# A change to a kernel

A Trainium2 kernel in raw Bass. Each change is traced through the code before it is run; then its result is given, and at the end why.

## The inputs

From the reference program:

~~~python
D_MODEL = 1024
BATCH = 1
SEQ = 1024
DEPTH = 1
CONV_WIDTH = D_MODEL // 2
CONV_K = 3
N_HEADS = 4
HEAD_DIM = D_MODEL // 16
V_DIM = 2 * HEAD_DIM
ATTN_WIDTH = N_HEADS * V_DIM
N_BRANCH = 2
D_FF = 4 * D_MODEL
Q_BLOCK = 128
EPS = 1e-6
IN_WIDTH = 3 * CONV_WIDTH + 3 * ATTN_WIDTH + N_BRANCH * D_MODEL
kernel_name = "hybrid_shortconv_diffattn_alibi_encoder"
_drawn_inputs = setup_inputs
def setup_inputs(seed: int = 0) -> dict:
    key = jax.random.key(seed)
    ks = jax.random.split(key, 12)
    f32 = jnp.float32
    n = lambda k, shp: jax.random.normal(k, shp, dtype=f32)
    return {
        "x": n(ks[0], (BATCH, SEQ, D_MODEL)),
        "w_in": n(ks[1], (DEPTH, D_MODEL, IN_WIDTH)) * D_MODEL ** -0.5,
        "b_gate": 0.01 * n(ks[2], (DEPTH, N_BRANCH, D_MODEL)),
        "conv_w": n(ks[3], (DEPTH, CONV_K, CONV_WIDTH)) * CONV_K ** -0.5,
        "w_conv_out": n(ks[4], (DEPTH, CONV_WIDTH, D_MODEL)) * CONV_WIDTH ** -0.5,
        "lambda_qk": 0.1 * n(ks[5], (DEPTH, 4, HEAD_DIM)),
        "subln_g": 1.0 + 0.02 * n(ks[6], (DEPTH, V_DIM)),
        "w_attn_out": n(ks[7], (DEPTH, ATTN_WIDTH, D_MODEL)) * ATTN_WIDTH ** -0.5,
        "w_o": n(ks[8], (DEPTH, D_MODEL, D_MODEL)) * D_MODEL ** -0.5,
        "norm_g": 1.0 + 0.02 * n(ks[9], (DEPTH, 4, D_MODEL)),
        "w_ff1": n(ks[10], (DEPTH, D_MODEL, D_FF)) * D_MODEL ** -0.5,
        "w_ff2": n(ks[11], (DEPTH, D_FF, D_MODEL)) * D_FF ** -0.5,
    }
def setup_inputs(seed=0):
    import zlib
    import numpy as np
    out = dict(_drawn_inputs(seed))
    spreads = {}
    factors = {'b_gate': 8.0, 'subln_g': 5.575}
    for name, (base, spread) in spreads.items():
        noise = np.random.default_rng([zlib.crc32(name.encode()), seed]).standard_normal(out[name].shape)
        drawn = base * np.exp(spread * noise) if base else spread * noise
        out[name] = __import__('jax').numpy.asarray(drawn.astype(out[name].dtype))
    for name, factor in factors.items():
        out[name] = (out[name] * factor).astype(out[name].dtype)
    return out
~~~

## The kernel

This version passes the check below. Parts that the changes do not touch are left out, as marked.

~~~python
from contextlib import ExitStack
import concourse.bass as bass
from concourse import mybir
ALU = mybir.AluOpType
ACT = mybir.ActivationFunctionType
F32 = mybir.dt.float32
F32R = mybir.dt.float32r
P = 128
D = 1024
S = 1024
KT = D // P
TT = S // P
HALF = 512
NH = S // HALF
CONV_K = 3
CT = D // 2 // P
HEADS = 4
HD = D // 16
QB = S // P
FF = 4 * D
FFC = 4
# ... lines 22 to 24 left out
SCALE = HD ** -0.5
SLOPES = [2.0 ** (-8.0 * (h + 1) / HEADS) for h in range(HEADS)]
RING = 2
PAR_G = 0
PAR_B = PAR_G + 4 * KT
PAR_C = PAR_B + 2 * KT
PAR_S = PAR_C + CONV_K * CT
NPAR = PAR_S + 1
COL_H, COL_B, COL_C = 0, CT * P, 2 * CT * P
COL_Q = 3 * CT * P
# ... lines 35 to 59 stand in the diff
          w_ff1, w_ff2, out):
    ctx = ExitStack()
    def sb(name, shape, dt=F32, scope=None):
        return (scope or ctx).enter_context(nc.sbuf_tensor(name, shape, dt))
    def sem(name):
        return ctx.enter_context(nc.semaphore(name))
    with ctx:
        act_hl = [sb("act_hi", [P, KT, S], F32R), sb("act_lo", [P, KT, S], F32R)]
        w_raw = [sb(f"w_raw{s}", [P, KT, P]) for s in range(RING)]
        w_hl = [[sb(f"w_hi{s}", [P, KT, P], F32R), sb(f"w_lo{s}", [P, KT, P], F32R)] for s in range(RING)]
# ... lines 70 to 79 stand in the diff
        weight2, eps, spare, maxima = small[:, 6:7], small[:, 7:8], small[:, 8:9], small[:, 10:12]
        dots, dot_exp, lam_diff = small[:, 12:14], small[:, 14:16], small[:, 16:17]
        with ExitStack() as scope:
            z = sb("z", [P, CT, S], scope=scope)
            o = sb("o", [P, HEADS, S], scope=scope)
            with ExitStack() as loop_scope:
                table = sb("alibi", [P, 2 * S - P], scope=loop_scope)
# ... lines 87 to 111 stand in the diff
        acc = sb("acc", [P, KT, S])
# ... lines 113 to 119 stand in the diff
        ost = [sb(f"ost{s}", [P, D]) for s in range(2)]
        psum = ctx.enter_context(nc.psum_tensor("psum", [P, 8, HALF], F32))
        SB, TBK = 2, 6
        gates = nc.dram_tensor("gates_scratch", [2, KT, P, S], F32, kind="Internal").ap()
        x_landed = [sem(f"x_landed{t}") for t in range(TT)]
        par_landed = sem("par_landed")
        setup = sem("setup")
        vec_setup = sem("vector_setup")
        par_t = sem("par_transposed")
# ... lines 129 to 135 stand in the diff
        xt_done = sem("x_transposed")
        u_hi = sem("u_hi")
        u_ready = sem("u_ready")
        w_landed = [sem(f"w_landed{s}") for s in range(RING)]
        w_hi = sem("w_hi_ready")
        w_split = sem("w_split")
        proj_done = sem("proj_done")
        qk_hi = sem("qk_hi")
        qk_ready = sem("qk_ready")
# ... lines 145 to 148 left out
        z_ready = sem("z_ready")
        bias_ready = sem("gate_bias_ready")
        gate_ready = sem("gate_ready")
        gate_stored = [sem(f"gate_stored{s}") for s in range(2)]
        tb_done = sem("tb_done")
        tb_hi = sem("tb_hi")
        tb_free = sem("tb_free")
        s_done = sem("scores_done")
        s_read = sem("scores_read")
        table_ready = sem("alibi_scaled")
        max_ready = sem("max_ready")
        exp_done = sem("exp_done")
        combine = sem("combine_steps")
        a_ready = sem("a_ready")
# ... lines 163 to 171 stand in the diff
        gate_landed = [sem(f"gate_landed{s}") for s in range(2)]
        br_done = sem("branches_done")
# ... lines 174 to 202 left out
        stored = [sem(f"stored{s}") for s in range(2)]
        x_tiles = x.rearrange("b (t p) d -> p (b t) d", p=P)
# ... lines 205 to 219 stand in the diff
                eng.wait_ge(semaphore, value)
# ... lines 221 to 256 stand in the diff
            with sp.Fori(0, KT // RING) as i:
                for j in range(RING):
                    load(i * RING + (P_WO + j), j, (w_raw[j][:], w_o_t[:, :, bass.ds(i * (RING * P) + j * P, P)]))
            sp.wait_ge(br_done, 4 * KT)
            for t in range(TT):
                sp.dma_start(x2[:, t], x_tiles[:, t]).then_inc(x2_landed, 16)
            with sp.Fori(0, CHUNKS) as i:
                for j in range(FFC):
                    load(i * FF_PANELS + (P_FF + j), j % RING,
                         (w_raw[j % RING][:], w1_t[:, :, bass.ds(i * (FFC * P) + j * P, P)]))
                for j in range(KT // 2):
                    slot = (FFC + j) % RING
# ... lines 269 to 277 left out
        def _(pool):
# ... lines 279 to 290 left out
            with pool.Fori(0, KT) as i:
                for h in range(NH):
                    pool.wait_ge(msq_ready, i * NH + (h + 1))
                    pool.wait_ge(msq_added, i * NH + (h + NH - 1))
                    nc.gpsimd.tensor_tensor(ssq[h][:], ssq[h][:], fsq[h][:], ALU.add).then_inc(msq_added, 1)
# ... lines 296 to 298 left out
        def _(pe):
            pe.sem_inc(m_ready, 2)
            pe.sem_inc(f_ready, 2)
            def product(bank, stat, moving, kts):
                terms = [(kt, a, b) for kt in kts for a, b in PASSES]
                for t, (kt, a, b) in enumerate(terms):
                    mm = nc.tensor.matmul(bank, stat(a, kt), moving(b, kt), start=(t == 0),
# ... lines 306 to 333 stand in the diff
                            pe.wait_ge(qk_ready, i * 4 + (3 + h))
                        elif kind == "h":
                            pe.wait_ge(vt_ready, i * 2 + (1 + h))
                        elif kind == "c":
# ... lines 338 to 367 stand in the diff
                            mm = nc.tensor.transpose(psum[:, TBK + k // 4, (k % 4) * P:(k % 4 + 1) * P],
                                                     src[:, k * P:(k + 1) * P], ident[:])
                        mm.then_inc(tb_done, 1)
                    elif kind == "AV":
# ... lines 372 to 393 stand in the diff
                    for h in range(NH):
                        for br in range(2):
                            pe.wait_ge(br_read, i * (4 * RING) + (4 * j + 2 * h + br + 1))
                            src = (z_hl, o_hl)[br]
                            product(psum[:, 2 * h + br], lambda a, kt: w_hl[j][a][:, CT * br + kt],
                                    lambda b, kt: src[b][:, kt, half_cols[h]], range(CT)).then_inc(br_done, 1)
            pe.wait_ge(br_read, 4 * KT + 4)
            pe.wait_ge(merged_ready, NH * KT)
            with pe.Fori(0, KT // RING) as i:
                for j in range(RING):
                    pe.wait_ge(w_split, i * RING + (P_WO + j + 1))
# ... lines 405 to 460 left out
            for t in range(TT):
                if t % 4 == 0:
                    pe.wait_ge(y_ready, KT * (t // 4 + 1))
                wait(pe, ost_ready[t % 2], 2 * (t // 2))
                for kt in range(KT):
                    mm = nc.tensor.transpose(psum[:, 2 * (t % 2) + kt // 4, (kt % 4) * P:(kt % 4 + 1) * P],
                                             m[:, kt, t * P:(t + 1) * P], ident[:])
# ... lines 468 to 473 stand in the diff
            def squares(n, src):
                wait(act, sq_summed, n - 1)
                nc.scalar.activation(fsq[n % 2][:], src, ACT.Square).then_inc(sq_ready, 1)
            act.wait_ge(dots_ready, 2)
# ... lines 478 to 511 stand in the diff
                                                 ).then_inc(h_ready, 1)
# ... lines 513 to 527 stand in the diff
                            nc.scalar.activation(e[c][:], e[c][:], ACT.Exp, scale=SCALE, bias=neg_max[:, c:c + 1],
                                                 accum_out=exp_sum[:, c:c + 1]).then_inc(exp_done, 1)
                    elif kind in ("VT", "T"):
# ... lines 531 to 561 stand in the diff
                    split_hi(i * RING + (P_BR + j + 1), (j + 1) % RING, i + (P_BR + j + 1) // RING)
            with act.Fori(0, KT // RING) as i:
                for j in range(RING):
                    for h in range(NH):
# ... lines 566 to 568 left out
                        nc.scalar.activation(fsq[h][:], psum[:, h], ACT.Square).then_inc(msq_ready, 1)
# ... lines 570 to 623 left out
        def _(dve):
            vec = nc.vector
            def lo_part(dst_hl, idx, src, semaphore, gain=None):
                hi, lo = dst_hl[0][idx].bitcast(F32), dst_hl[1][idx]
                if gain is None:
                    return vec.tensor_tensor(lo, src, hi, ALU.subtract).then_inc(semaphore, 1)
                return vec.scalar_tensor_tensor(out=lo, in0=src, scalar=gain, in1=hi, op0=ALU.mult,
                                                op1=ALU.subtract).then_inc(semaphore, 1)
            def split_lo(panel, slot):
                dve.wait_ge(w_hi, panel + 1)
                vec.tensor_tensor(w_hl[slot][1][:], w_raw[slot][:], w_hl[slot][0][:].bitcast(F32), ALU.subtract
                                  ).then_inc(w_split, 1)
            vec.memset(eps, EPS).then_inc(vec_setup, 1)
            dve.wait_ge(par_landed, 16 * 5)
            for c in range(2):
                wait(dve, dots_ready, c)
                vec.tensor_tensor_reduce(out=lq_junk[:], in0=lqk[:, 2 * c], in1=lqk[:, 2 * c + 1], scale=1.0,
                                         scalar=0.0, op0=ALU.mult, op1=ALU.add, accum_out=dots[:, c:c + 1]
                                         ).then_inc(dots_ready, 1)
# ... lines 643 to 655 stand in the diff
                dve.wait_ge(row_rstd, h + 1)
# ... lines 657 to 691 stand in the diff
                                    if tap == 0:
                                        dve.wait_ge(c_ready, i * 2 + 2)
                                        vec.tensor_scalar(one(z, i), win, wc, None, ALU.mult).then_inc(taps, 1)
                                    else:
                                        dve.wait_ge(taps, i * CONV_K + tap)
# ... lines 697 to 708 stand in the diff
                                              ).then_inc(table_ready, 1)
                        if n == 0:
                            dve.wait_ge(table_ready, i + 1)
                        dve.wait_ge(s_done, i * QB + (n + 1))
                        vec.memset(spare, 0.0)
                        start = S - P - P * n
                        for c in range(2):
                            ins = vec.tensor_tensor_reduce(
                                out=e[c][:], in0=psum[:, SB + 2 * c:SB + 2 * c + 2].rearrange("p b c -> p (b c)"),
                                in1=table[:, start:start + S], scale=1.0, scalar=-3.0e38, op0=ALU.add, op1=ALU.max,
                                accum_out=maxima[:, c:c + 1])
# ... lines 720 to 722 left out
                    elif kind == "C":
# ... lines 724 to 727 left out
                        vec.tensor_scalar(weight2, recip[:, 1:2], neg_lam, None, ALU.mult).then_inc(combine, 1)
                        dve.wait_ge(combine, blk * 3 + 2)
                        vec.tensor_scalar(e[1][:], e[1][:], weight2, None, ALU.mult).then_inc(combine, 1)
                        dve.wait_ge(combine, blk * 3 + 3)
                        vec.scalar_tensor_tensor(out=e[0][:], in0=e[0][:], scalar=recip[:, 0:1], in1=e[1][:],
                                                 op0=ALU.mult, op1=ALU.add).then_inc(a_ready, 1)
                    elif kind in ("VT", "T"):
                        dve.wait_ge(tb_hi, i * (QB + 1) + {"VT": 1, "T": 2 + n if n < 7 else 0}[kind])
                        if kind == "VT":
                            lo_part(v_hl, slice(None), tb_tiles, tb_free)
                        else:
                            lo_part(at_hl, (slice(None), slice(None), slice((n % 4) * P, (n % 4 + 1) * P)), tb_tiles,
                                    tb_free)
                    elif kind == "AV":
# ... lines 742 to 763 stand in the diff
                        n = NH * j + h
                        for br in range(2):
# ... lines 766 to 768 left out
                            vec.scalar_tensor_tensor(out=prod[br][:], in0=gate_in[h][:, br], scalar=1.0,
                                                     in1=psum[:, 2 * h + br], op0=ALU.add, op1=ALU.mult
# ... lines 771 to 873 left out
~~~

## The check

Each version is built for the chip and then run in the instruction-level simulator with its race detector on. The run must end, and the outputs must be finite and agree with the reference within bounds. A version can fail by a data race, a semaphore race, a deadlock, NaN or inf, wrong values, a read of memory that it has not written, or a refusal by the build. The simulator fills memory that was never written with NaN and refuses most reads of bytes that still belong to an earlier tile.

## Change 1, to the kernel above

~~~diff
--- before.py
+++ after.py
@@ -35,25 +35,35 @@
 COL_K = COL_Q + HEADS * P
 COL_V = COL_K + HEADS * P
 COL_G = COL_V + HEADS * P
-OPENING = [("q", 0), ("q", 1), ("k", 0), ("k", 1)]
-OPENING_WITH_TAIL = [("q", 0), ("C", 7), ("q", 1), ("T", 7), ("k", 0), ("AV", 1), ("k", 1)]
-REST = [("v", 0), ("v", 1), ("S", 0), ("M", 0), ("h", 0), ("C", 0), ("VT", 0), ("S", 1), ("h", 1), ("T", 0),
-        ("M", 1), ("c", 0), ("C", 1), ("S", 2), ("c", 1), ("T", 1), ("M", 2), ("b", 0), ("C", 2), ("S", 3),
-        ("b", 1), ("T", 2), ("M", 3), ("g", 0), ("C", 3), ("S", 4), ("g", 1), ("T", 3), ("M", 4), ("g", 2),
-        ("AV", 0), ("C", 4), ("S", 5), ("g", 3), ("T", 4), ("M", 5), ("g", 4), ("C", 5), ("S", 6), ("g", 5),
-        ("T", 5), ("M", 6), ("g", 6), ("C", 6), ("S", 7), ("g", 7), ("T", 6), ("M", 7)]
-TAIL = [("C", 7), ("T", 7), ("AV", 1)]
+TURN = [("q", 0), ("C", 7), ("q", 1), ("T", 7), ("k", 0), ("AV", 1), ("k", 1), ("v", 0), ("O", 1), ("v", 1),
+        ("S", 0), ("h", 0), ("VT", 0), ("M", 0), ("h", 1), ("C", 0), ("S", 1), ("c", 0), ("T", 0), ("M", 1),
+        ("c", 1), ("C", 1), ("S", 2), ("b", 0), ("T", 1), ("M", 2), ("b", 1), ("C", 2), ("S", 3), ("g", 0),
+        ("T", 2), ("M", 3), ("g", 1), ("C", 3), ("S", 4), ("T", 3), ("M", 4), ("g", 2), ("C", 4), ("AV", 0), ("S", 5),
+        ("T", 4), ("M", 5), ("g", 3), ("C", 5), ("O", 0), ("S", 6), ("T", 5), ("M", 6), ("C", 6), ("S", 7), ("T", 6),
+        ("M", 7)]
+FROM_LAST_HEAD = [("C", 7), ("T", 7), ("AV", 1), ("O", 1)]
+FIRST_TURN = [x for x in TURN if x not in FROM_LAST_HEAD]
+AFTER = [[("g", 0), ("C", 7), ("g", 1), ("T", 7), ("g", 2), ("AV", 1), ("ZS", 0), ("ZS", 1), ("g", 3), ("O", 1)],
+         [("ZS", 2), ("ZS", 3), ("g", 0), ("OS", 0), ("OS", 1), ("g", 1), ("OS", 2), ("OS", 3), ("g", 2), ("g", 3)]]
 PANELS = ["q", "k", "v", "h", "c", "b", "g"]
-HEAD_PANELS = 10
+GATE_PANELS = 2
+HEAD_PANELS = len(PANELS) - 1 + GATE_PANELS
 HEAD_UNITS = 2 * HEAD_PANELS
-TB_USES = 11
-TB = {("VT", 0): 0, ("AV", 0): 5, ("AV", 1): 10}
-TB.update({("T", t): 1 + t + (t > 3) for t in range(QB)})
+GATE_TURNS = 2 * KT // GATE_PANELS
+TB = {x: n for n, x in enumerate([x for x in FIRST_TURN if x[0] in ("VT", "T", "AV", "O")]
+                                 + [x for x in FROM_LAST_HEAD if x[0] != "C"])}
+TB_USES = len(TB)
 PASSES = ((0, 0), (0, 1), (1, 0))
-def unit_of(kind, n):
-    return 2 * PANELS.index(kind) + n
+def unit_of(i, kind, n, after=False):
+    if after:
+        return i * (2 * GATE_PANELS) + (2 * HEADS * (len(PANELS) - 1) + n)
+    return i * HEAD_UNITS + (2 * PANELS.index(kind) + n)
+def panel_of(i, kind, n, after=False, ahead=0):
+    per, first = (GATE_PANELS, HEADS * (len(PANELS) - 1)) if after else (HEAD_PANELS, PANELS.index(kind))
+    j = first + n // 2 + ahead
+    return i * per + j, j % RING, i * (per // RING) + j // RING
 def tb_use(i, kind, n):
-    return i * TB_USES + (TB[kind, n] - (TB_USES if (kind, n) in (("T", 7), ("AV", 1)) else 0))
+    return (i - ((kind, n) in FROM_LAST_HEAD)) * TB_USES + TB[kind, n]
 def one(ap, i):
     return ap[:, bass.ds(i, 1)].rearrange("p o c -> p (o c)")
 def build(nc, x, w_in, b_gate, conv_w, w_conv_out, lambda_qk, subln_g, w_attn_out, w_o, norm_g,
@@ -70,10 +80,11 @@
         ident = sb("ident", [P, P])
         ones = sb("ones", [P, P])
         par = sb("par", [P, NPAR + 2])
-        bhalf = sb("bhalf", [P, 2 * KT])
-        gate_bias = sb("gate_bias", [P, 4])
+        gate_bias = sb("gate_bias", [P, GATE_PANELS])
         stats = sb("stats", [P, 2 * TT])
         small = sb("small", [P, 20])
+        staging = [sb(f"staging{s}", [P, HALF]) for s in range(2)]
+        dev = sb("dev", [P, HALF])
         neg_lam = par[:, NPAR:NPAR + 1]
         sub_gain = par[:, NPAR + 1:NPAR + 2]
         neg_max, exp_sum, recip = small[:, 0:2], small[:, 2:4], small[:, 4:6]
@@ -87,25 +98,23 @@
                 inner = sb("inner", [P, S + 2], scope=loop_scope)
                 with ExitStack() as s1:
                     xn = sb("xn", [P, TT, D], scope=s1)
-                    xsq = sb("xsq", [P, D], scope=s1)
+                    xsq = [sb(f"xsq{s}", [P, D], scope=s1) for s in range(2)]
                     par_rows = sb("par_rows", [NPAR, P], scope=s1)
                     lqk = sb("lqk", [P, 4, HD], scope=s1)
                     lq_junk = sb("lq_junk", [P, HD], scope=s1)
                 with ExitStack() as s2:
-                    q_hl = [sb("q_hi", [P, S], F32R, s2), sb("q_lo", [P, S], F32R, s2)]
-                    k_hl = [sb("k_hi", [P, S], F32R, s2), sb("k_lo", [P, S], F32R, s2)]
-                    vt = sb("vt", [P, S], scope=s2)
+                    q_st = [sb(f"q_stack{c}", [P, S], F32R, s2) for c in range(2)]
+                    k_st = [sb(f"k_stack{c}", [P, S], F32R, s2) for c in range(2)]
+                    k_lo = sb("k_lo", [P, S], F32R, s2)
                     v_hl = [sb("v_hi", [P, TT, P], F32R, s2), sb("v_lo", [P, TT, P], F32R, s2)]
                     e = [sb(f"e{c}", [P, S], scope=s2) for c in range(2)]
+                    vt = e[1]
                     at_hl = [sb("at_hi", [P, TT, HALF], F32R, s2), sb("at_lo", [P, TT, HALF], F32R, s2)]
-                    gate_out = [sb(f"gate_out{s}", [P, HALF], scope=s2) for s in range(2)]
             with ExitStack() as s3:
                 z_hl = [sb("z_hi", [P, CT, S], F32R, s3), sb("z_lo", [P, CT, S], F32R, s3)]
                 o_hl = [sb("o_hi", [P, HEADS, S], F32R, s3), sb("o_lo", [P, HEADS, S], F32R, s3)]
                 gate_in = [sb(f"gate_in{s}", [P, 2, HALF], scope=s3) for s in range(2)]
                 prod = [sb(f"prod{s}", [P, HALF], scope=s3) for s in range(3)]
-                osq = [sb(f"osq{s}", [P, HALF], scope=s3) for s in range(2)]
-                odev = sb("odev", [P, HALF], scope=s3)
         m = sb("m", [P, KT, S])
         with ExitStack() as s4:
             x2 = sb("x2", [P, TT, D], scope=s4)
@@ -113,7 +122,6 @@
         relu = [sb(f"relu{s}", [P, HALF]) for s in range(2)]
         fsq = [sb(f"fsq{s}", [P, HALF]) for s in range(2)]
         ssq = [sb(f"ssq{s}", [P, HALF]) for s in range(2)]
-        dev = sb("dev", [P, HALF])
         rstd = sb("rstd", [P, HALF])
         with ExitStack() as s5:
             f_hl = [sb("f_hi", [P, FFC, S], F32R, s5), sb("f_lo", [P, FFC, S], F32R, s5)]
@@ -129,7 +137,7 @@
         par_ready = sem("par_ready")
         dots_ready = sem("lambda_dots_ready")
         dot_exp_ready = sem("lambda_exp_ready")
-        row_sums = sem("row_sums")
+        row_sums = [sem(f"row_sums{s}") for s in range(2)]
         row_dev = sem("row_deviations")
         row_rstd = sem("row_rstd")
         xn_ready = sem("x_normed")
@@ -163,9 +171,7 @@
         zhi_ready = sem("z_hi_ready")
         zlo_ready = sem("z_lo_ready")
         osq_ready = sem("o_squares_ready")
-        osum_done = sem("o_sums_done")
         odev_ready = sem("o_deviations_ready")
-        orstd_ready = sem("o_rstd_ready")
         o_scaled = sem("o_scaled")
         ohi_ready = sem("o_hi_ready")
         olo_ready = sem("o_lo_ready")
@@ -205,15 +211,17 @@
         out_tiles = out.rearrange("b (t p) d -> p (b t) d", p=P)
         w_in_t, w_co_t, w_ao_t, w_o_t, w1_t, w2_t = (
             w.rearrange("l (k p) n -> p (l k) n", p=P) for w in (w_in, w_conv_out, w_attn_out, w_o, w_ff1, w_ff2))
-        P_BR = HEADS * HEAD_PANELS
+        P_BR = HEADS * (len(PANELS) - 1) + 2 * KT
         P_WO = P_BR + KT
         P_FF = P_WO + KT
         FF_PANELS = FFC + KT // 2
         P_END = P_FF + CHUNKS * FF_PANELS
-        O_UNITS = HEADS * NH
+        GATE_UNITS = 2 * GATE_PANELS
         FF1_UNITS, FF2_UNITS = NH * FFC, NH * KT
         FF_UNITS = FF1_UNITS + FF2_UNITS
         tb_tiles = psum[:, TBK:TBK + 2].rearrange("p b (k c) -> p (b k) c", c=P)
+        own = [slice(c * HD, (c + 1) * HD) for c in range(2)]
+        other = [own[1], own[0]]
         half_cols = [slice(h * HALF, (h + 1) * HALF) for h in range(NH)]
         def wait(eng, semaphore, value):
             if not isinstance(value, int) or value > 0:
@@ -221,36 +229,35 @@
         block = ctx.enter_context(nc.Block())
         @block.sync
         def _(sp):
-            for t in range(TT):
-                sp.dma_start(xn[:, t], x_tiles[:, t]).then_inc(x_landed[t], 16)
-                if t == 0:
-                    for src, a, b in ((norm_g, PAR_G, PAR_B), (b_gate, PAR_B, PAR_C), (conv_w, PAR_C, PAR_S)):
-                        sp.dma_start(par_rows[a:b, :], src.rearrange("l n (k c) -> (l n k) c", c=P)
-                                     ).then_inc(par_landed, 16)
-                    sp.dma_start(par_rows[PAR_S:NPAR, :], subln_g).then_inc(par_landed, 16)
-                    sp.dma_start(lqk[:].rearrange("p n c -> p (n c)"),
-                                 lambda_qk.rearrange("l n c -> l (n c)").to_broadcast([P, 4 * HD])
-                                 ).then_inc(par_landed, 16)
             def load(panel, slot, *pairs):
                 wait(sp, w_split, panel - (RING - 1))
                 for dst, src in pairs:
                     sp.dma_start(dst, src).then_inc(w_landed[slot], 32 // len(pairs))
-            def head_panels(i):
-                columns = [(COL_Q, 1), (COL_K, 1), (COL_V, 1), (COL_H, 1), (COL_C, 1), (COL_B, 1)]
-                columns += [(COL_G + g * P, 4) for g in range(4)]
-                for j, (col, stride) in enumerate(columns):
-                    load(i * HEAD_PANELS + j, j % RING,
-                         (w_raw[j % RING][:], w_in_t.rearrange("p k (b c) -> p k b c", c=P)
-                          [:, :, bass.ds(i * stride + col // P, 1)].rearrange("p k b c -> p k (b c)")))
-            head_panels(0)
+            def w_in_panel(panel, slot, column):
+                load(panel, slot, (w_raw[slot][:], w_in_t.rearrange("p k (b c) -> p k b c", c=P)
+                                   [:, :, bass.ds(column, 1)].rearrange("p k b c -> p k (b c)")))
+            def head_panels(i, js):
+                columns = [i + col // P for col in (COL_Q, COL_K, COL_V, COL_H, COL_C, COL_B)]
+                columns += [i * GATE_PANELS + (COL_G // P + g) for g in range(GATE_PANELS)]
+                for j in js:
+                    w_in_panel(i * HEAD_PANELS + j, j % RING, columns[j])
+            for h in range(NH):
+                for t in range(h * TT // NH, (h + 1) * TT // NH):
+                    sp.dma_start(xn[:, t], x_tiles[:, t]).then_inc(x_landed[t], 16)
+                head_panels(0, [h])
+            head_panels(0, range(NH, HEAD_PANELS))
             with sp.Fori(1, HEADS) as i:
-                head_panels(i)
+                head_panels(i, range(HEAD_PANELS))
+            with sp.Fori(HEADS, GATE_TURNS) as i:
+                for g in range(GATE_PANELS):
+                    w_in_panel(i * GATE_PANELS + (P_BR - 2 * KT + g), g % RING, i * GATE_PANELS + (COL_G // P + g))
             with sp.Fori(0, KT // RING) as i:
                 for j in range(RING):
                     cols = bass.ds(i * (RING * P) + j * P, P)
                     load(i * RING + (P_BR + j), j, (w_raw[j][:, 0:CT], w_co_t[:, :, cols]),
                          (w_raw[j][:, CT:KT], w_ao_t[:, :, cols]))
                     for h in range(NH):
+                        sp.wait_ge(gate_stored[h], i * (16 * RING) + 16 * (KT + j + 1))
                         sp.wait_ge(br_read, i * (4 * RING) + 4 * j + 2 * h + 2)
                         sp.dma_start(gate_in[h][:], gates[:, bass.ds(i * RING + j, 1), :, half_cols[h]]
                                      .rearrange("b o p c -> p (b o) c")).then_inc(gate_landed[h], 16)
@@ -306,28 +313,26 @@
                                           stop=(t == len(terms) - 1))
                 return mm
             pe.wait_ge(par_landed, 16 * 5)
-            pe.wait_ge(setup, 5)
+            pe.wait_ge(setup, 3)
             nc.tensor.transpose(psum[:, 7, 0:NPAR], par_rows[:], ident[0:NPAR, 0:NPAR]).then_inc(par_t, 1)
-            for h in range(NH):
+            def turn_x(h):
                 pe.wait_ge(xn_ready, (h + 1) * (TT // NH))
                 for kt in range(KT):
                     n = h * KT + kt
                     wait(pe, u_ready, n - 3)
                     for t in range(4):
-                        mm = nc.tensor.transpose(psum[:, n % 4, t * P:(t + 1) * P],
+                        mm = nc.tensor.transpose(psum[:, SB + n % 4, t * P:(t + 1) * P],
                                                  xn[:, 4 * h + t, kt * P:(kt + 1) * P], ident[:])
                     mm.then_inc(xt_done, 1)
-            pe.wait_ge(u_ready, NH * KT)
-            def walk(i, steps):
+            def walk(i, steps, after=False):
                 for kind, n in steps:
                     if kind in PANELS:
-                        u = unit_of(kind, n)
-                        j, h = u // 2, u % 2
-                        slot = j % RING
+                        h = n % NH
+                        panel, slot, _ = panel_of(i, kind, n, after)
                         if h == 0:
-                            pe.wait_ge(w_split, i * HEAD_PANELS + (j + 1))
+                            pe.wait_ge(w_split, panel + 1)
                         if kind == "q":
-                            wait(pe, gate_ready, i * 8 - (1 - h))
+                            wait(pe, gate_ready, i * GATE_UNITS - (1 - h))
                         elif kind == "k":
                             pe.wait_ge(qk_ready, i * 4 + (1 + h))
                         elif kind == "v":
@@ -338,30 +343,32 @@
                             pe.wait_ge(h_ready, i * 2 + (1 + h))
                         elif kind == "b":
                             pe.wait_ge(c_ready, i * 2 + (1 + h))
-                        elif n < 2:
+                        elif n < 2 and not after:
                             pe.wait_ge(z_ready, i * 2 + (1 + h))
                         else:
-                            pe.wait_ge(gate_ready, i * 8 + (n - 1))
+                            pe.wait_ge(gate_ready, i * GATE_UNITS + (n - 1))
                         product(psum[:, h], lambda a, kt: w_hl[slot][a][:, kt],
                                 lambda b, kt: act_hl[b][:, kt, half_cols[h]], range(KT)).then_inc(proj_done, 1)
                     elif kind == "S":
                         if n == 0:
                             pe.wait_ge(qk_ready, i * 4 + 4)
                         wait(pe, s_read, i * QB + n)
-                        for a, b in PASSES:
+                        for c in range(2):
                             for half in range(NH):
-                                for c in range(2):
-                                    rows = slice(c * HD, (c + 1) * HD)
-                                    mm = nc.tensor.matmul(psum[:, SB + 2 * c + half],
-                                                          q_hl[a][rows, n * P:(n + 1) * P],
-                                                          k_hl[b][rows, half_cols[half]],
-                                                          start=((a, b) == PASSES[0]), stop=((a, b) == PASSES[-1]))
+                                nc.tensor.matmul(psum[:, SB + 2 * c + half], q_st[c][:, n * P:(n + 1) * P],
+                                                 k_st[c][:, half_cols[half]], start=True, stop=False)
+                        for half in range(NH):
+                            for c in range(2):
+                                mm = nc.tensor.matmul(psum[:, SB + 2 * c + half], q_st[c][own[c], n * P:(n + 1) * P],
+                                                      k_lo[own[c], half_cols[half]], start=False, stop=True)
                         mm.then_inc(s_done, 1)
                     elif kind in ("VT", "T"):
                         if kind == "VT":
                             pe.wait_ge(vt_ready, i * 2 + 2)
                         else:
                             pe.wait_ge(a_ready, i * QB + (n + 1 if n < 7 else 0))
+                        if (kind, n) == ("T", 4):
+                            pe.wait_ge(osq_ready, i * 2 + 1)
                         wait(pe, tb_free, tb_use(i, kind, n))
                         src = vt if kind == "VT" else e[0]
                         for k in range(TT):
@@ -372,22 +379,28 @@
                         pe.wait_ge(tb_free, tb_use(i, kind, n))
                         product(psum[:, TBK], lambda a, kt: v_hl[a][:, kt], lambda b, kt: at_hl[b][:, kt],
                                 range(TT)).then_inc(tb_done, 1)
-            walk(0, OPENING + REST)
+                    elif kind == "O":
+                        pe.wait_ge(osq_ready, i * 2 - n + 1)
+                        pe.wait_ge(tb_free, tb_use(i, kind, n))
+                        nc.tensor.matmul(psum[:, TBK], ones[:], dev[:], start=True, stop=True).then_inc(tb_done, 1)
+            turn_x(0)
+            pe.wait_ge(u_ready, KT)
+            walk(0, FIRST_TURN[:1])
+            turn_x(1)
+            pe.wait_ge(u_ready, NH * KT)
+            walk(0, FIRST_TURN[1:])
             with pe.Fori(1, HEADS) as i:
-                walk(i, OPENING_WITH_TAIL + REST)
-            walk(HEADS, TAIL)
-            for s in range(2):
-                pe.wait_ge(gate_stored[s], 16 * 4 * HEADS)
+                walk(i, TURN)
+            walk(HEADS, AFTER[0], True)
+            pe.wait_ge(s_read, HEADS * QB)
             pe.wait_ge(tb_free, HEADS * TB_USES)
             pe.sem_inc(br_read, 4)
-            for n in range(O_UNITS):
-                pe.wait_ge(osq_ready, n + 1)
-                wait(pe, odev_ready, n - 1)
-                nc.tensor.matmul(psum[:, TBK + n % 2], ones[:], osq[n % 2][:], start=True, stop=True
-                                 ).then_inc(osum_done, 1)
-            pe.wait_ge(gate_ready, 8 * HEADS)
+            walk(HEADS + 1, AFTER[1], True)
+            with pe.Fori(HEADS + len(AFTER), GATE_TURNS) as i:
+                walk(i, [("g", n) for n in range(GATE_UNITS)], True)
+            pe.wait_ge(gate_ready, GATE_TURNS * GATE_UNITS)
             pe.wait_ge(zlo_ready, CT)
-            pe.wait_ge(olo_ready, O_UNITS)
+            pe.wait_ge(olo_ready, HEADS)
             with pe.Fori(0, KT // RING) as i:
                 for j in range(RING):
                     pe.wait_ge(w_split, i * RING + (P_BR + j + 1))
@@ -468,6 +481,11 @@
                 mm.then_inc(yt_done, 1)
         @block.scalar
         def _(act):
+            for src, a, b in ((norm_g, PAR_G, PAR_B), (b_gate, PAR_B, PAR_C), (conv_w, PAR_C, PAR_S)):
+                act.dma_start(par_rows[a:b, :], src.rearrange("l n (k c) -> (l n k) c", c=P)).then_inc(par_landed, 16)
+            act.dma_start(par_rows[PAR_S:NPAR, :], subln_g).then_inc(par_landed, 16)
+            act.dma_start(lqk[:].rearrange("p n c -> p (n c)"),
+                          lambda_qk.rearrange("l n c -> l (n c)").to_broadcast([P, 4 * HD])).then_inc(par_landed, 16)
             def split_hi(panel, slot, turns):
                 act.wait_ge(w_landed[slot], turns * 32 + 32)
                 nc.scalar.activation(w_hl[slot][0][:], w_raw[slot][:], ACT.Copy).then_inc(w_hi, 1)
@@ -478,34 +496,41 @@
             nc.scalar.activation(dot_exp, dots, ACT.Exp).then_inc(dot_exp_ready, 1)
             act.wait_ge(vec_setup, 1)
             for h in range(NH):
-                for t in range(4 * h, 4 * h + 4):
+                for t in range(4 * h, 4 * h + 4, 2):
                     act.wait_ge(x_landed[t], 16)
-                    wait(act, row_sums, t)
-                    nc.scalar.activation(xsq[:], xn[:, t], ACT.Square, accum_out=stats[:, t:t + 1]
-                                         ).then_inc(row_sums, 1)
-                act.wait_ge(row_sums, 4 * h + 4)
+                    wait(act, row_sums[0], t // 2)
+                    nc.scalar.activation(xsq[0][:], xn[:, t], ACT.Square, accum_out=stats[:, t:t + 1]
+                                         ).then_inc(row_sums[0], 1)
+                for s in range(2):
+                    act.wait_ge(row_sums[s], 2 * h + 2)
                 nc.scalar.activation(stats[:, TT + 4 * h:TT + 4 * h + 4], stats[:, 4 * h:4 * h + 4], ACT.Sqrt,
                                      bias=eps, scale=1.0 / D).then_inc(row_dev, 1)
-            act.wait_ge(par_ready, 1)
-            for h in range(NH):
+                if h == 0:
+                    split_hi(0, 0, 0)
+                    act.wait_ge(par_ready, 1)
                 for kt in range(KT):
                     n = h * KT + kt
                     act.wait_ge(xt_done, n + 1)
-                    nc.scalar.activation(act_hl[0][:, kt, half_cols[h]], psum[:, n % 4], ACT.Copy,
+                    nc.scalar.activation(act_hl[0][:, kt, half_cols[h]], psum[:, SB + n % 4], ACT.Copy,
                                          scale=par[:, PAR_G + kt:PAR_G + kt + 1]).then_inc(u_hi, 1)
             nc.scalar.preload_act_table(ACT.Exp)
-            split_hi(0, 0, 0)
-            def walk(i, steps):
+            def walk(i, steps, after=False):
                 for kind, n in steps:
                     if kind in PANELS:
-                        u = unit_of(kind, n)
-                        j, h = u // 2, u % 2
+                        h = n % NH
                         if kind not in "cb" or h == 0:
-                            act.wait_ge(proj_done, i * HEAD_UNITS + (u + 1))
-                        if kind in "qk":
-                            nc.scalar.activation((q_hl if kind == "q" else k_hl)[0][:, half_cols[h]], psum[:, h],
-                                                 ACT.Copy).then_inc(qk_hi, 1)
+                            act.wait_ge(proj_done, unit_of(i, kind, n, after) + 1)
+                        if kind == "q":
+                            for c in range(2):
+                                ins = nc.scalar.activation(q_st[c][own[c], half_cols[h]], psum[own[c], h], ACT.Copy)
+                            ins.then_inc(qk_hi, 1)
+                        elif kind == "k":
+                            for c in range(2):
+                                for rows in (own[c], other[c]):
+                                    ins = nc.scalar.activation(k_st[c][rows, half_cols[h]], psum[own[c], h], ACT.Copy)
+                            ins.then_inc(qk_hi, 1)
                         elif kind == "v":
+                            wait(act, a_ready, i * QB)
                             nc.scalar.activation(vt[:, half_cols[h]], psum[:, h], ACT.Copy).then_inc(vt_ready, 1)
                         elif kind == "h":
                             nc.scalar.activation(inner[:, 1 + h * HALF:1 + (h + 1) * HALF], psum[:, h], ACT.Copy
@@ -513,15 +538,14 @@
                         elif kind == "g":
                             if n == 0:
                                 act.wait_ge(bias_ready, i + 1)
-                            wait(act, gate_stored[h], i * 64 + 16 * (n // 2))
-                            nc.scalar.activation(gate_out[h][:], psum[:, h], ACT.Tanh, scale=0.5,
+                            wait(act, gate_stored[h], i * (16 * GATE_PANELS) + 16 * (n // 2))
+                            nc.scalar.activation(staging[h][:], psum[:, h], ACT.Tanh, scale=0.5,
                                                  bias=gate_bias[:, n // 2:n // 2 + 1]).then_inc(gate_ready, 1)
-                            act.wait_ge(gate_ready, i * 8 + (n + 1))
-                            act.dma_start(one(gates.rearrange("b k p s -> p (b k) s"), i * 4 + n // 2)[:, half_cols[h]],
-                                          gate_out[h][:]).then_inc(gate_stored[h], 16)
+                            act.wait_ge(gate_ready, i * GATE_UNITS + (n + 1))
+                            act.dma_start(one(gates.rearrange("b k p s -> p (b k) s"), i * GATE_PANELS + n // 2)
+                                          [:, half_cols[h]], staging[h][:]).then_inc(gate_stored[h], 16)
                         if h == 0:
-                            split_hi(i * HEAD_PANELS + (j + 1), (j + 1) % RING,
-                                     i * (HEAD_PANELS // RING) + (j + 1) // RING)
+                            split_hi(*panel_of(i, kind, n, after, 1))
                     elif kind == "M":
                         act.wait_ge(max_ready, i * QB + (n + 1))
                         for c in range(2):
@@ -531,31 +555,31 @@
                         act.wait_ge(tb_done, tb_use(i, kind, n) + 1)
                         dst = v_hl[0][:] if kind == "VT" else at_hl[0][:, :, (n % 4) * P:(n % 4 + 1) * P]
                         nc.scalar.activation(dst, tb_tiles, ACT.Copy).then_inc(tb_hi, 1)
-            walk(0, OPENING + REST)
+                    elif kind == "AV":
+                        wait(act, o_scaled, i * 2 - n)
+                        act.wait_ge(tb_done, tb_use(i, kind, n) + 1)
+                        nc.scalar.activation(dev[:], psum[:, TBK], ACT.Square).then_inc(osq_ready, 1)
+                    elif kind == "O":
+                        act.wait_ge(tb_done, tb_use(i, kind, n) + 1)
+                        nc.scalar.activation(dev[:], psum[:, TBK], ACT.Sqrt, bias=eps, scale=1.0 / (2 * HD)
+                                             ).then_inc(odev_ready, 1)
+                    elif kind == "ZS":
+                        act.wait_ge(z_ready, NH * HEADS)
+                        act.wait_ge(s_read, QB * HEADS)
+                        nc.scalar.activation(z_hl[0][:, n], z[:, n], ACT.Copy).then_inc(zhi_ready, 1)
+                    elif kind == "OS":
+                        act.wait_ge(tb_free, HEADS * TB_USES)
+                        act.wait_ge(o_scaled, 2 * n + 2)
+                        nc.scalar.activation(o_hl[0][:, n], o[:, n], ACT.Copy).then_inc(ohi_ready, 1)
+            walk(0, FIRST_TURN)
             with act.Fori(1, HEADS) as i:
-                walk(i, OPENING_WITH_TAIL + REST)
-            walk(HEADS, TAIL)
-            act.wait_ge(tb_free, HEADS * TB_USES)
-            for s in range(2):
-                act.wait_ge(gate_stored[s], 16 * 4 * HEADS)
-            for ct in range(CT):
-                nc.scalar.activation(z_hl[0][:, ct], z[:, ct], ACT.Copy).then_inc(zhi_ready, 1)
+                walk(i, TURN)
+            for n, steps in enumerate(AFTER):
+                walk(HEADS + n, steps, True)
+            nc.scalar.preload_act_table(ACT.Tanh)
+            with act.Fori(HEADS + len(AFTER), GATE_TURNS) as i:
+                walk(i, [("g", n) for n in range(GATE_UNITS)], True)
             nc.scalar.preload_act_table(ACT.Sqrt)
-            def o_square(n):
-                wait(act, osum_done, n - 1)
-                nc.scalar.activation(osq[n % 2][:], o[:, n // NH, half_cols[n % NH]], ACT.Square
-                                     ).then_inc(osq_ready, 1)
-            o_square(0)
-            for n in range(O_UNITS):
-                if n + 1 < O_UNITS:
-                    o_square(n + 1)
-                act.wait_ge(osum_done, n + 1)
-                wait(act, orstd_ready, n)
-                nc.scalar.activation(odev[:], psum[:, TBK + n % 2], ACT.Sqrt, bias=eps, scale=1.0 / (2 * HD)
-                                     ).then_inc(odev_ready, 1)
-                act.wait_ge(o_scaled, n + 1)
-                nc.scalar.activation(o_hl[0][:, n // NH, half_cols[n % NH]], o[:, n // NH, half_cols[n % NH]],
-                                     ACT.Copy).then_inc(ohi_ready, 1)
             with act.Fori(0, KT // RING) as i:
                 for j in range(RING):
                     act.wait_ge(br_done, i * (4 * RING) + (4 * j + 1))
@@ -643,13 +667,23 @@
             dve.wait_ge(par_t, 1)
             vec.tensor_copy(par[:, 0:NPAR], psum[:, 7, 0:NPAR]).then_inc(par_ready, 1)
             dve.wait_ge(par_ready, 1)
-            vec.tensor_scalar(bhalf[:], par[:, PAR_B:PAR_C], 0.5, None, ALU.mult).then_inc(vec_setup, 1)
             vec.tensor_scalar(sub_gain, par[:, PAR_S:NPAR], 1.0 - LAM_INIT, None, ALU.mult).then_inc(vec_setup, 1)
+            dve.wait_ge(setup, 5)
+            vec.scalar_tensor_tensor(out=table[:], in0=table[:], scalar=-1.0, in1=table[:], op0=ALU.mult,
+                                     op1=ALU.min).then_inc(vec_setup, 1)
+            dve.wait_ge(vec_setup, 3)
+            vec.tensor_scalar(table[:], table[:], SLOPES[0] / SCALE, None, ALU.mult).then_inc(table_ready, 1)
             dve.wait_ge(dot_exp_ready, 1)
             vec.tensor_tensor(lam_diff, dot_exp[:, 1:2], dot_exp[:, 0:1], ALU.subtract).then_inc(vec_setup, 1)
             dve.wait_ge(vec_setup, 4)
             vec.tensor_scalar(neg_lam, lam_diff, -LAM_INIT, None, ALU.add).then_inc(vec_setup, 1)
             for h in range(NH):
+                for t in range(4 * h + 1, 4 * h + 4, 2):
+                    dve.wait_ge(x_landed[t], 16)
+                    wait(dve, row_sums[1], t // 2)
+                    vec.tensor_tensor_reduce(out=xsq[1][:], in0=xn[:, t], in1=xn[:, t], scale=1.0, scalar=0.0,
+                                             op0=ALU.mult, op1=ALU.add, accum_out=stats[:, t:t + 1]
+                                             ).then_inc(row_sums[1], 1)
                 dve.wait_ge(row_dev, h + 1)
                 cols = slice(TT + 4 * h, TT + 4 * h + 4)
                 vec.reciprocal(stats[:, cols], stats[:, cols]).then_inc(row_rstd, 1)
@@ -657,35 +691,32 @@
                 for t in range(4 * h, 4 * h + 4):
                     vec.tensor_scalar(xn[:, t], xn[:, t], stats[:, TT + t:TT + t + 1], None, ALU.mult
                                       ).then_inc(xn_ready, 1)
-            dve.wait_ge(setup, 5)
-            vec.scalar_tensor_tensor(out=table[:], in0=table[:], scalar=-1.0, in1=table[:], op0=ALU.mult,
-                                     op1=ALU.min).then_inc(vec_setup, 1)
-            dve.wait_ge(vec_setup, 6)
-            vec.tensor_scalar(table[:], table[:], SLOPES[0] / SCALE, None, ALU.mult).then_inc(table_ready, 1)
-            for h in range(NH):
+                if h == 0:
+                    split_lo(0, 0)
                 for kt in range(KT):
                     n = h * KT + kt
                     dve.wait_ge(u_hi, n + 1)
-                    lo_part(act_hl, (slice(None), kt, half_cols[h]), psum[:, n % 4], u_ready,
+                    lo_part(act_hl, (slice(None), kt, half_cols[h]), psum[:, SB + n % 4], u_ready,
                             par[:, PAR_G + kt:PAR_G + kt + 1])
-            split_lo(0, 0)
-            def walk(i, steps):
+            def walk(i, steps, after=False):
                 for kind, n in steps:
                     if kind in PANELS:
-                        u = unit_of(kind, n)
-                        j, h = u // 2, u % 2
+                        h = n % NH
+                        u = unit_of(i, kind, n, after)
                         cols = half_cols[h]
                         if kind in "qk":
-                            dve.wait_ge(qk_hi, i * 4 + (u + 1))
-                            lo_part(q_hl if kind == "q" else k_hl, (slice(None), cols), psum[:, h], qk_ready)
+                            dve.wait_ge(qk_hi, i * 4 + (2 * "qk".index(kind) + h + 1))
+                            for c in range(2):
+                                hi = (q_st if kind == "q" else k_st)[c][own[c], cols].bitcast(F32)
+                                lo = q_st[c][other[c], cols] if kind == "q" else k_lo[own[c], cols]
+                                ins = vec.tensor_tensor(lo, psum[own[c], h], hi, ALU.subtract)
+                            ins.then_inc(qk_ready, 1)
                         elif kind == "c":
-                            dve.wait_ge(proj_done, i * HEAD_UNITS + (u + 1))
+                            dve.wait_ge(proj_done, u + 1)
                             dve.wait_ge(h_ready, i * 2 + (h + 1))
                             span = inner[:, 1 + h * HALF:1 + (h + 1) * HALF]
                             vec.tensor_tensor(span, psum[:, h], span, ALU.mult).then_inc(c_ready, 1)
-                            if h == 0:
-                                vec.tensor_copy(gate_bias[:], bhalf[:, bass.ds(i * 4, 4)]).then_inc(bias_ready, 1)
-                            else:
+                            if h == 1:
                                 for tap in range(CONV_K):
                                     wc = par[:, bass.ds(i + (PAR_C + tap * CT), 1)]
                                     win = inner[:, tap:tap + S]
@@ -697,12 +728,16 @@
                                         vec.scalar_tensor_tensor(out=one(z, i), in0=win, scalar=wc, in1=one(z, i),
                                                                  op0=ALU.mult, op1=ALU.add).then_inc(taps, 1)
                         elif kind == "b":
-                            dve.wait_ge(proj_done, i * HEAD_UNITS + (u + 1))
+                            dve.wait_ge(proj_done, u + 1)
                             dve.wait_ge(taps, i * CONV_K + CONV_K)
                             vec.tensor_tensor(one(z, i)[:, cols], psum[:, h], one(z, i)[:, cols], ALU.mult
                                               ).then_inc(z_ready, 1)
+                        if (kind, n) == (("g", 0) if after else ("c", 0)):
+                            wait(dve, gate_ready, i * GATE_UNITS)
+                            vec.tensor_scalar(gate_bias[:], par[:, bass.ds(i * GATE_PANELS + PAR_B, GATE_PANELS)], 0.5,
+                                              None, ALU.mult).then_inc(bias_ready, 1)
                         if h == 0:
-                            split_lo(i * HEAD_PANELS + (j + 1), (j + 1) % RING)
+                            split_lo(*panel_of(i, kind, n, after, 1)[:2])
                     elif kind == "M":
                         if n == 0 and not isinstance(i, int):
                             vec.tensor_scalar(table[:], table[:], SLOPES[1] / SLOPES[0], None, ALU.mult
@@ -742,22 +777,27 @@
                         dve.wait_ge(tb_done, tb_use(i, kind, n) + 1)
                         vec.tensor_scalar(one(o, i - n)[:, half_cols[n]], psum[:, TBK], 1.0, None, ALU.mult
                                           ).then_inc(tb_free, 1)
-            walk(0, OPENING + REST)
+                    elif kind == "O":
+                        k = i * 2 - n
+                        dve.wait_ge(odev_ready, k + 1)
+                        vec.reciprocal(dev[:], dev[:]).then_inc(tb_free, 1)
+                        dve.wait_ge(tb_free, tb_use(i, kind, n) + 1)
+                        span = one(o, i - n)[:, half_cols[n]]
+                        vec.scalar_tensor_tensor(out=span, in0=span, scalar=sub_gain, in1=dev[:], op0=ALU.mult,
+                                                 op1=ALU.mult).then_inc(o_scaled, 1)
+                    elif kind == "ZS":
+                        dve.wait_ge(zhi_ready, n + 1)
+                        lo_part(z_hl, (slice(None), n), z[:, n], zlo_ready)
+                    elif kind == "OS":
+                        dve.wait_ge(ohi_ready, n + 1)
+                        lo_part(o_hl, (slice(None), n), o[:, n], olo_ready)
+            walk(0, FIRST_TURN)
             with dve.Fori(1, HEADS) as i:
-                walk(i, OPENING_WITH_TAIL + REST)
-            walk(HEADS, TAIL)
-            for ct in range(CT):
-                dve.wait_ge(zhi_ready, ct + 1)
-                lo_part(z_hl, (slice(None), ct), z[:, ct], zlo_ready)
-            for n in range(O_UNITS):
-                span = o[:, n // NH, half_cols[n % NH]]
-                dve.wait_ge(odev_ready, n + 1)
-                vec.reciprocal(prod[0][:], odev[:]).then_inc(orstd_ready, 1)
-                dve.wait_ge(orstd_ready, n + 1)
-                vec.scalar_tensor_tensor(out=span, in0=span, scalar=sub_gain, in1=prod[0][:], op0=ALU.mult,
-                                         op1=ALU.mult).then_inc(o_scaled, 1)
-                dve.wait_ge(ohi_ready, n + 1)
-                lo_part(o_hl, (slice(None), n // NH, half_cols[n % NH]), span, olo_ready)
+                walk(i, TURN)
+            for n, steps in enumerate(AFTER):
+                walk(HEADS + n, steps, True)
+            with dve.Fori(HEADS + len(AFTER), GATE_TURNS) as i:
+                walk(i, [("g", n) for n in range(GATE_UNITS)], True)
             with dve.Fori(0, KT // RING) as i:
                 for j in range(RING):
                     for h in range(NH):
~~~

### Trace

1. Hunks in order.
 - Constants: TURN with O and moved steps, AFTER lists, GATE_PANELS 2, HEAD_PANELS 8, TB rebuilt, `unit_of`, `panel_of`, `tb_use`.
 - Buffers: `bhalf`, `gate_out`, `osq` and `odev` go; `staging` and `dev` become persistent; `xsq` doubles; `q_st`, `k_st` and `k_lo` arrive; `vt = e[1]`.
 - Semaphores: `row_sums` doubles; `osum_done` and `orstd_ready` go.
 - SP: parameter loads leave, x loads interleave with panels 0 and 1, gate turns 4..7 are added, and `gate_in` waits on `gate_stored`.
 - PE: setup wait 3, `turn_x` on banks 2..5, stacked scores, an O step on bank 6.
 - ACT: parameter DMAs, even row sums, AV, O, ZS and OS steps.
 - DVE: table work moves earlier, odd row sums, `gate_bias` built from `par`, O, ZS and OS steps.

2. Space, in bytes per partition. act 65536, w_raw 8192, w_hl 16384, ident and ones 1024, small tensors about 448, staging and dev 6144: 97728. z and o bring 130496, table and inner about 11808: 142304. s2 is 8192+8192+4096+8192+8192+32768 = 69632, for a sum of 211936. The Trainium skill's SBUF page gives about 208 KiB usable, 212992. The s3 end is 130496+79872 = 210368. The later part is 97728+65536+14336+32768 = 210368. All fit, with about 1 KiB spare at the tightest.

3. Panel counts. Units run q,k,v,h,c,b,g0..g3, so 16 per turn. In AFTER, `i*4 + 48 + n` at i=4 gives 64, which follows 4*16. Panels: `i*2+24` gives 32 at i=4, slot 0, turns 4+12 = 16. At i=7, n=2, ahead 1: 14+26 = 40 = P_BR, slot 0. SP uses `i*2 + 24 + g`, the same numbers. The counts agree.

4. Start. SP loads x0..3, then panel 0. ACT sums t=0,2 and DVE t=1,3; `row_sums[s]` reaches 2, then 4. DVE scales four tiles and runs `split_lo(0, 0)`, whose w_hi comes from ACT's `split_hi(0, 0, 0)` before its par_ready wait. par_ready needs par_t, which needs the parameter DMAs issued first on ACT. No cycle. Transposes use banks 2..5, q0 uses bank 0. At n=8 PE waits u_ready 5, already met by KT. q0 reads only half 0 of act_hl. ACT writes `q_st` over xn only after xt_done 16. That aliasing holds.

5. `pe.wait_ge(setup, 3)`: is `ident` among the first three pool increments? The pool lines are left out, so this stays open. `ones` is first read after DVE's setup 5 wait, through xn_ready.

6. vec_setup: eps 1, sub_gain 2, table 3 (waited), lam_diff 4 (waited), neg_lam 5. The old wait for 6 also covered neg_lam. Now the later DVE wait on row_rstd, raised by a reciprocal issued after neg_lam on the strict FIFO, comes before any C step.

7. Stacked scores. `q_st[c]` holds hi on own rows and lo on other rows; `k_st[c]` holds the hi of head part c on both halves. The 128-row product gives hi·hi + lo·hi, and `k_lo` adds hi·lo. Each bank opens once with start=True. The shifted outputs start at 0 or 64. PE order puts S7 before the next q projection, and ACT waits for proj_done, so overwriting `q_st` is safe. S0 waits qk_ready 4i+4. DVE's pair carries its increment on the last of two FIFO instructions.

8. TB order: VT 0, T0..T3 1..4, AV0 5, T4 6, O0 7, T5 8, T6 9, T7 10, AV1 11, O1 12; 13 uses. In TURN, T7, AV1 and O1 of the last head precede VT. At i=1, O1 is use 12; at i=4, use 3*13+12 = 51, and the final wait is 52. Each use increments tb_free once.

9. `dev`. AV0 in turn i waits o_scaled 2i, AV1 waits 2i-1. O0 waits osq_ready 2i+1, O1 waits 2i. ACT's Sqrt overwrites `dev` only after the ones matmul has raised tb_done. DVE inverts it after odev_ready and waits tb_free use+1 before reading. At i=0: AV0 no wait, O0 waits 1, odev 1. At i=4: AV1 waits 7, O1 reaches 8. No stale read.

10. Bank 6 after AV. DVE raises tb_free without knowing that ACT has read. Before T4, PE waits osq_ready 2i+1; before O1, it waits 2i. So PE never overwrites ACT's source. But ACT's Square and DVE's `tensor_scalar(... psum[:, TBK] ...)` both wait for tb_done, and nothing orders the two reads. The Trainium skill's PSUM page says two engines reading one bank and quadrant together also collide on hardware. Whether this simulator counts two reads as a conflict is not shown; no byte is written in either, so an overlap test on memory finds nothing. This remains a risk.

11. `vt = e[1]`. The v copy waits a_ready 8i, after the last combine. M0 rewrites e[1] on DVE after its VT step, which waited tb_hi and so tb_done. Each M(n+1) follows T(n) in TURN, so e[0] is safe.

12. Gates. The bias step waits gate_ready 4i and ACT waits bias_ready i+1; total gate_ready is 8*4 = 32. `gate_stored[h]` grows 32 per turn, with one DMA in flight per slot. SP for k=2i+j waits 16*(8+k+1), which includes index 8+k. q in the next turn waits 4i-1 and 4i, so banks 0 and 1 are free.

13. ZS and OS. From the table base, z_hi is 0..16384 and z_lo 16384..32768, over table, inner, q_st, k_st, k_lo and the start of v_hi. ACT waits z_ready 8 and s_read 32. z_lo panel 3 touches v_hi near 32264, and DVE writes it after its AV1 step saw tb_done. OS waits tb_free 52 and o_scaled 2n+2. `gate_in` lies over at_hl and waits br_read, raised after tb_free 52.

14. Deadlock over TURN: PE's T4 needs ACT's AV0, which needs only O1 of the previous head; PE's O0 precedes S6, and ACT and DVE meet it after C5 in the same order. No cycle appears.

15. Weighing: no certain fault was found. The riskiest new access is ACT's Square read of bank 6; its data is protected by `pe.wait_ge(osq_ready, i * 2 + 1)` and the O wait, though not against DVE's simultaneous read. If the check counts that pair, a PSUM conflict comes first. The setup count is the other open point. The forecast is a pass.

Verdict before the run: it passes the check (chance of passing: 64 in 100).

### Result

The version failed with a data race.

~~~text
PsumBankConflict: PSUM bank conflict (core 0): DVE READ(psum) and the earlier Activation READ(psum) both use PSUM bank 6, partitions 0-31, and nothing orders them: the earlier instruction is Activation instruction #75 and engine DVE is only synchronized with Activation instructions through #74.
Prior Instruction I-3294 : ACT Activation wait:S[tb_done]>=6 out=[dt.float32@dev_set:[[512, 128], [1, 512]]] in=[dt.float32@psum_set+3072:[[4096, 128], [1, 512]], 0, 1, 0] func=ActivationFunctionType.Square  update:S[o_squares_ready]++1
Current Instruction I-4385 : DVE TensorScalarPtr wait:S[tb_done]>=6 out=[dt.float32@o_set:[[4096, 128], [1, 512]]] in=[dt.float32@psum_set+3072:[[4096, 128], [1, 512]], 1] op0=AluOpType.mult reverse0=False op1=AluOpType.bypass reverse1=False apply_transpose=False is_tensor_scalar_addr=False is_scalar_tensor_tensor=False is_tensor_tensor_scan=False negate_second_output=False  update:S[tb_free]++1
~~~

## Trying a fix

Step 10 found it: prior I-3294 is the Square of ("AV", 0), current I-4385 the DVE copy, both waiting on tb_done 6, in bank 6. DVE knows Activation only through #74, so its copy must wait for Square #75's own osq_ready count.

~~~diff
--- before.py
+++ after.py
@@ -776,4 +776,5 @@
                     elif kind == "AV":
                         dve.wait_ge(tb_done, tb_use(i, kind, n) + 1)
+                        dve.wait_ge(osq_ready, i * 2 - n + 1)
                         vec.tensor_scalar(one(o, i - n)[:, half_cols[n]], psum[:, TBK], 1.0, None, ALU.mult
                                           ).then_inc(tb_free, 1)
~~~

AV 0 waits for 2i + 1 and AV 1 for 2i, exactly the count its own Square raises, so the DVE read follows the Activation read for both halves. No cycle arises: that Square needs only o_scaled from an earlier O step of DVE. No buffer or count changes. The open points are the Pool order behind setup 3 and faults in later turns that this stop hid; passing is likely. Chance of passing: 83 in 100.

The patched version passed the check.

The pass confirms that the missing order between the two reads was the fault, and no second fault shows in the check; the patched version was not run on a chip. The patch cures it, giving up only the overlap of the Square and the copy. "needs only o_scaled" is false: that Square also waits for `tb_done`, from PE. ACT could instead wait for the copy's `tb_free`, before its Square.

## Why change 1 failed

The deciding rule stands in the message and in the Trainium skill's page on PSUM: two engines on one bank and quadrant must be ordered, even when both read.

The DVE copy also stands in the earlier passing kernel. There ACT had no AV step, so DVE was the only reader of the result.

The fault could show on a chip too, if the two reads overlap in time: that page reports `PSUM_COLLISION` on every execute for overlapping ScalarE and VectorE reads, mostly with wrong data. This kernel on a chip: not run.

The trace in hindsight. Step 10 found the exact pair and cited the rule, but discounted it: "no byte is written in either, so an overlap test on memory finds nothing". That weighed the pair by a test that compares bytes, although the step itself left open whether the check counts two reads. The result reports a clash over a bank, not over a written byte.

Step 15 repeated the error. It stated "no certain fault was found" and forecast a pass, although it conceded that the waits on PE's side do not cover DVE's simultaneous read. It did name this pair as the riskiest new access, but a pair that no semaphore orders breaks the cited rule and should have been counted as a fault.

The other open point of step 15, `pe.wait_ge(setup, 3)`, is left unchanged in the patched version, so it was not a failure in this check. Step 14 says that ACT's AV0 "needs only O1 of the previous head". That leaves out the same wait for `tb_done`, from PE's own AV step; its conclusion that no cycle appears is not changed by this.

The recounts of steps 3, 8 and 9 hold.

To carry over. When a change lets two engines access one PSUM bank in the same 32-partition quadrant, look for an order between the two accesses, direct or through other engines. A shared wait on TensorE's completion does not order two readers, and two reads are enough for a conflict.
